# A change to a kernel

A Trainium2 kernel in raw Bass. Each change is traced through the code before it is run; then its result is given, and at the end why.

## The inputs

From the reference program:

~~~python
D_MODEL = 1024
BATCH = 1
SEQ = 512
DEPTH = 1
EPS = 1e-6
NEG = -1e30
A_HEADS = 8
A_KV_HEADS = 2
A_HEAD_DIM = 64
WINDOW = 128
BLOCK = 128
N_BUCKETS = 32
MAX_DISTANCE = 128
B_HEADS = 8
Q_LORA = 384
KV_LORA = 256
NOPE_DIM = 64
ROPE_DIM = 32
V_DIM = 64
ROPE_THETA = 10000.0
A_WIDTH = A_HEADS * A_HEAD_DIM
B_WIDTH = B_HEADS * V_DIM
MIX_WIDTH = A_WIDTH + B_WIDTH
IN_SPLITS = (A_WIDTH, A_KV_HEADS * A_HEAD_DIM, A_KV_HEADS * A_HEAD_DIM, Q_LORA, KV_LORA, ROPE_DIM)
IN_WIDTH = sum(IN_SPLITS)
N_EXPERTS = 16
EXPERT_FF = 1024
CAPACITY_FACTOR = 2
GRID_W = 64
CTX_LEN = 256
N_MIXERS = 2
A_HEADS_2 = 4
A_DK = 128
A_DV = 256
N_DIR = 2
CHUNK = 64
D_FF = 2816
A_PROJ = 2 * A_HEADS_2 * A_DK + A_HEADS_2 * A_DV + D_MODEL + 2 * N_DIR * A_HEADS_2
N_A = sum(1 for i in range(DEPTH) if i % N_MIXERS == 0)
N_B = DEPTH - N_A
_drawn_inputs = setup_inputs
def setup_inputs(seed=0):
    out = dict(first_inputs(seed))
    for name, value in second_inputs(seed + 1).items():
        if name != "x":
            out[name + "_2"] = value
    return out
def setup_inputs(seed=0):
    import zlib
    import numpy as np
    out = dict(_drawn_inputs(seed))
    spreads = {}
    factors = {'a_sink': 8.0,
     'b_mod_2': 3.183,
     'g_mix_2': 3.853,
     'g_ffn_2': 5.35,
     'a_head_gain_2': 8.0,
     'f_b_conv_2': 8.0}
    for name, (base, spread) in spreads.items():
        noise = np.random.default_rng([zlib.crc32(name.encode()), seed]).standard_normal(out[name].shape)
        drawn = base * np.exp(spread * noise) if base else spread * noise
        out[name] = __import__('jax').numpy.asarray(drawn.astype(out[name].dtype))
    for name, factor in factors.items():
        out[name] = (out[name] * factor).astype(out[name].dtype)
    return out
~~~

## The kernel

This version passes the check below. Parts that the changes do not touch are left out, as marked.

~~~python
from contextlib import ExitStack
import math
import numpy as np
import concourse.bass as bass
from concourse import mybir
F32 = mybir.dt.float32
F32R = mybir.dt.float32r
ALU = mybir.AluOpType
ACT = mybir.ActivationFunctionType
AX = mybir.AxisListType
P = 128
S = 512
D = 1024
NT = S // P
KD = D // P
# ... lines 16 to 21 left out
ZCH = 480
# ... lines 23 to 38 left out
XR = 24576
# ... lines 40 to 42 left out
QKV = 43136
SPARE = 51328
WORDS = 53190
SHARED = {
# ... lines 47 to 57 left out
    "act_front": "warm csil xT_h wi_h z_a zsqA zsqC stA_s stC_s zc qT_a kz",
# ... lines 59 to 68 left out
    "dve_front": "xT_l wi_l z_d zqk qT_d cT",
# ... lines 70 to 90 left out
    def inc(self, name, key=0, by=1):
        shared = SEM_OF.get(name, name)
        self.count[shared] = self.count.get(shared, 0) + by
        self.here[name, key] = self.count[shared]
        return self.sem(name), by
    def at(self, name, key=0):
        return self.sem(name), self.value(name, key)
# ... lines 98 to 123 left out
def program(nc, I, out, known):
# ... lines 125 to 129 left out
    with ctx:
        M = Marks(nc, ctx, known)
        inc, at = M.inc, M.at
# ... lines 133 to 136 left out
        R_LOW = place("r_low", 0, 12288, F32R)
        R_MID = place("r_mid", 12288, 12288, F32R)
# ... lines 139 to 141 left out
        RAW = place("raw", 0, 12288, F32)
        CONV = place("conv", SPARE, 3 * S, F32)
        PS = ctx.enter_context(nc.psum_tensor("ps", [P, 8 * HALF], F32))
# ... lines 145 to 154 left out
        def bank(b, n=HALF):
            return PS[:, b * HALF:b * HALF + n]
# ... lines 157 to 198 left out
        w_in, w_in_lo, w_in_hi = (view(v[:, 0:KD * 1440], KD) for v in (RAW, R_LOW, R_MID))
# ... lines 200 to 203 left out
        x_res = sb(XR, NT, D)
        xT_hi = [place(f"r_xhi{k}", T16 + k * S, S, F32R) for k in range(KD)]
        xT_lo = [place(f"r_xlo{k}", QKV + k * S, S, F32R) for k in range(KD)]
# ... lines 207 to 252 left out
        def expert_cols(c, kk, hf):
            s = ring_slot(c)
            if c < 2 * RINGN and s - s % 2 in BY_COLS:
                return cols_place(s)[:, 2 * kk + hf, :]
            return ring[s][:, kk, hf * HALF:(hf + 1) * HALF]
# ... lines 258 to 345 left out
        T_ACT = (2, 5, 7)
        yT_hi, yT_lo = ([R_MID[:, n * S:(n + 1) * S] for n in at_] for at_ in ((0, 1, 2, 3, 5, 6, 7, 8), (4, 13, 14, 15, 9, 10, 11, 12)))
        wo2_raw = [RAW[:, i * 4096:(i + 1) * 4096] for i in range(2)]
        wo2_lo = [R_LOW[:, i * 4096:(i + 1) * 4096] for i in range(2)]
        wo2_hi = [R_MID[:, 8192:12288], R_ACT[:, D:5 * D]]
        GROUP = 12
        PIECES = [("up", j) for j in range(6)] + [("down", j) for j in range(3)] \
            + [("up", j) for j in range(6, NF // 2)] + [("down", j) for j in range(3, 6)]
        def w_raw(q, o=0, n=4096):
            return RAW[:, (8 + q) % 3 * 4096 + o:(8 + q) % 3 * 4096 + o + n]
        def w_lo(q, o=0, n=4096):
            return R_LOW[:, (8 + q) % 3 * 4096 + o:(8 + q) % 3 * 4096 + o + n]
        def w_hi(q, o=0, n=4096):
            at_ = (Z - T16, 0)[q % 2] + o
            return R_TOP[:, at_:at_ + n]
        def piece_end(q):
            kind, j = PIECES[q]
            return ("pe_up", (2 * j + 1, 1)) if kind == "up" else ("pe_dn", (j, 3, 1))
        hF_hi = [R_MID[:, 8192 + k * S:8192 + (k + 1) * S] for k in range(KD)]
        hF_lo, hF_x = ([place(f"r_f{n}{k}", (QKV + 3072 + k * S, Z + 4096 + (k - 2) * S, MODROW + (k - 5) * S)[(k >= 2) + (k >= 5)],
                              S, dt)[:, :] for k in range(KD)] for n, dt in (("l", F32R), ("x", F32)))
        def g_at(f, part):
            n = 2 * (f % GROUP) + part
            return R_MID[:, n * S:(n + 1) * S] if n < 16 else R_ACT[:, D + (n - 16) * S:D + (n - 15) * S]
        def g_hi(f):
            return g_at(f, 0)
        def g_lo(f):
# ... lines 373 to 378 stand in the diff
        EXPERT_ORDER = [("g", 0), ("u", 0), ("g", 1), ("u", 1), ("y", 0), ("y", 1)]
        @block.tensor
        def _(pe):
            owner = {}
            turn = [0]
            def claim(b, *freed_by):
                for m in owner.get(b, ()):
                    pe.wait_ge(*at(*m))
                owner[b] = freed_by
                return b
            def nb(key, *freed_by, banks=8):
                b = turn[0] % banks
                turn[0] += 1
                bank_of[key] = claim(b, *freed_by)
                return b
            def split_product(o, a_hi, a_lo, b_hi, b_lo, first, last):
                pe.matmul(o, a_hi, b_hi, start=first, stop=False)
                pe.matmul(o, a_hi, b_lo, start=False, stop=False)
                return pe.matmul(o, a_lo, b_hi, start=False, stop=last)
            pe.wait_ge(*at("const_in"))
# ... lines 399 to 421 stand in the diff
                    pe.wait_ge(*at("vec_in", "last"))
                    pe.transpose(bank(nb("vec2", ("cols2", 0)), P), vrow[:, 1, :], ident).then_inc(*inc("pe_vec2"))
# ... lines 424 to 430 stand in the diff
                        claim(7, ("cols", 0))
                        pe.wait_ge(*at("vec1_in", "last"))
                        pe.transpose(bank(7, P), vrow[:, 0, :], ident).then_inc(*inc("pe_vec"))
                        claim(6, ("bvec", 0))
                        pe.wait_ge(*at("hot_in"))
# ... lines 436 to 442 stand in the diff
                        mm = split_product(bank(bank_of["z", t, c], ZCH), xT_hi[kk][:, tok], xT_lo[kk][:, tok],
# ... lines 444 to 449 stand in the diff
                for t in range(NT):
                    if j == 0:
                        pe.wait_ge(*at("zqk", t))
                    if j == 5:
                        pe.wait_ge(*at("zc", t))
                    src = zqk[:, t, j * P:(j + 1) * P] if j < 5 else zr[:, t, (j - 4) * P:(j - 3) * P]
                    tr = pe.transpose(bank(b)[:, t * P:(t + 1) * P], src, ident)
                tr.then_inc(*inc("pe_T", j))
            pe.wait_ge(*at("qT_d", 2))
            pe.wait_ge(*at("qT_a", 3))
            pe.wait_ge(*at("kz", 3))
            pe.wait_ge(*at("z_a", (3, 1)))
            def keys(n):
                return max(0, n - 1), min(NT - 1, n + 1)
            def a_scores(b):
                n, g = divmod(b, 2)
                lo, hi = keys(n)
                for i in range(4):
                    h = 4 * g + i
                    x = nb(("As", b, i), ("As", (b, i)), banks=5)
                    r = slice(64 * (h % 2), 64 * (h % 2) + 64)
                    pe.matmul(bank(x, (hi - lo + 1) * P), qTa[r, h // 2, n * P:(n + 1) * P],
                              kz[r, g, lo * P:(hi + 1) * P], start=True, stop=True).then_inc(*inc("pe_As", (b, i)))
            def mod_half(m):
                k, half = divmod(m, 2)
                pe.wait_ge(*at(f"w_mod{m % 5}", m))
                for j2 in range(6):
# ... lines 477 to 483 left out
            for r in range(3):
                claim(5 + r, ("modrow", r))
            pe.wait_ge(*at("csil"))
            for b in range(8):
# ... lines 488 to 494 left out
                for i in range(4):
                    x = nb(("At", b, i), ("ptA_" + "da"[i % 2], (b, i)), banks=5)
                    pe.wait_ge(*at("Ap", (b, i)))
                    for kk in range(nk):
                        tr = pe.transpose(bank(x)[:, kk * P:(kk + 1) * P], pA[:, 4 * (b % 2) + i, kk * P:(kk + 1) * P], ident)
                    tr.then_inc(*inc("pe_At", (b, i)))
                x = nb(("Ao", b), ("oTa", b), banks=5)
                for i0 in (0, 2):
                    for i in (i0, i0 + 1):
                        pe.wait_ge(*at("ptA_" + "da"[i % 2], (b, i)))
                    for kk in range(nk):
                        for i in (i0, i0 + 1):
                            o = PS[64 * (i % 2):64 * (i % 2) + 64, x * HALF + (i // 2) * P:x * HALF + (i // 2 + 1) * P]
                            mm = pe.matmul(o, zr[:, lo + kk, g * AD:(g + 1) * AD], ptA[:, i, kk * P:(kk + 1) * P],
                                           start=(kk == 0), stop=(kk == nk - 1), skip_group_check=True)
# ... lines 510 to 536 left out
            def fixed(b, key, *freed_by):
                bank_of[key] = claim(b, *freed_by)
# ... lines 539 to 559 left out
            def b_scores(u):
# ... lines 561 to 566 left out
                c = slice(n * P, (n + 1) * P)
                split_product(bank(x), q_hi[:, c], q_lo[:, c], k_hi, k_lo, True, True).then_inc(*inc("pe_Bs", u))
            def b_values(g):
                x = fixed(7, ("Bo", g), ("oTb", g))
                for kk in range(NT):
                    for e in range(2):
                        if kk == 0:
                            pe.wait_ge(*at("ptB", 4 * g + 2 * e + 1))
                        h = 2 * (g // 2) + e
                        mm = pe.matmul(PS[64 * e:64 * e + 64, x * HALF:x * HALF + 256], vb[:, kk, h * VD:(h + 1) * VD],
                                       pT[g % 2][e][:, kk, :], start=(kk == 0), stop=(kk == NT - 1), skip_group_check=True)
# ... lines 578 to 590 left out
            for u in range(32):
# ... lines 592 to 595 left out
                for kk in range(NT):
                    tr = pe.transpose(bank(x)[:, kk * P:(kk + 1) * P], pB[u % 4][:, kk * P:(kk + 1) * P], ident)
# ... lines 598 to 605 left out
            def out_product(t, part, hfs=(0, 1)):
                for hf in hfs:
                    x = nb(("wo", t, part, hf), ("x1", (t, part, hf)), banks=7)
                    tok, col = slice(t * P, (t + 1) * P), slice(hf * HALF, (hf + 1) * HALF)
                    for k in range(4 * part, 4 * part + 4):
# ... lines 611 to 613 left out
                        mm = split_product(bank(x), oT_hi[k][:, tok], oT_lo[k][:, tok], wo_hi[:, k, col], wo_lo[:, k, col],
                                           k == 4 * part, k == 4 * part + 3)
                    mm.then_inc(*inc("pe_wo", (t, part, hf)))
            def turn_context(ks):
                for tt in range(NCT):
                    pe.wait_ge(*at("xc", tt))
                for k in ks:
# ... lines 621 to 646 left out
            def turn_rows(t, khs=(0, 1)):
                for kh in khs:
                    x = nb(("h2T", t, kh), ("h2T_" + "ad"[kh], t), banks=7)
                    pe.wait_ge(*at("x1", (t, 1, kh)))
                    for k in range(4):
                        tr = pe.transpose(bank(x)[:, k * P:(k + 1) * P], x_res[:, t, (4 * kh + k) * P:(4 * kh + k + 1) * P], ident)
# ... lines 653 to 672 left out
            claim(7, ("lgw", 0))
# ... lines 674 to 707 left out
            def gather(i):
                pe.wait_ge(*at("x_onehot", i))
                for hf in range(2):
                    claim(6 + hf, ("x_xe_" + "da"[hf], i))
# ... lines 712 to 719 left out
            def gate_cols(i):
                claim(5, ("x_gcol", i))
# ... lines 722 to 724 left out
            def turn_xe(i):
                for j in range(2):
                    pe.wait_ge(*at("x_xe_" + "da"[j], i))
                    claim(6 + j, ("x_xT_" + "da"[j], i))
# ... lines 729 to 731 left out
            def turn_act(i, e):
                claim(3, ("x_aT", (i, e)))
# ... lines 734 to 737 left out
            def scatter(i, n):
# ... lines 739 to 744 left out
                b = claim(scatter_bank(i, n), ("x_add", (i, n)))
# ... lines 746 to 748 left out
            def weights(i, n, b, lhsT, adds=None):
                for ch in range(4):
# ... lines 751 to 755 left out
                    for kk in range(2):
                        k = 2 * ch + kk
                        if c == NCHUNK - 1:
                            pe.wait_ge(*at(f"w_last{kk}"))
                        for hf in range(2):
                            mm = pe.matmul(PS[64 * hf:64 * hf + 64, b * HALF:(b + 1) * HALF], lhsT(k),
                                           expert_cols(c, kk, hf),
# ... lines 763 to 767 left out
            def context_product(p):
                for tt in range(NCT):
                    claim(6 + tt, ("cxe", (p, tt)))
# ... lines 771 to 780 left out
            def context_gates():
                bank_of["pgc"] = claim(5, ("gpc", 0))
# ... lines 783 to 794 left out
            for i in range(PAIRS):
# ... lines 796 to 798 left out
                weights(i, 0, claim(0, ("x_sil", (i, 0))), tokens(0))
                if i == 0:
                    gate_cols(0)
                weights(i, 1, claim(1, ("x_act", (i, 0))), tokens(0), adds=0)
                if i >= CX_FROM:
                    context_product(i - CX_FROM)
                weights(i, 2, claim(2, ("x_sil", (i, 1))), tokens(1), adds=4)
                turn_act(i, 0)
                claim(4, ("x_GT", i))
                pe.wait_ge(*at("x_selcur", i))
                pe.matmul(bank(4), selcur, posr, start=True, stop=True).then_inc(*inc("x_pe_posb", i))
                weights(i, 3, claim(0, ("x_act", (i, 1))), tokens(1))
# ... lines 811 to 816 left out
                weights(i, 4, claim(1, ("x_ye_a", (i, 0)), ("x_ye_d", (i, 0))), hidden(0))
# ... lines 818 to 821 left out
                weights(i, 5, claim(2, ("x_ye_a", (i, 1)), ("x_ye_d", (i, 1))), hidden(1))
            pe.wait_ge(*at("x_GT", PAIRS - 1))
            claim(3, ("x_aT", (PAIRS - 1, 1)))
# ... lines 825 to 853 left out
            def first_keys():
# ... lines 855 to 857 left out
                for k in range(KD):
                    pe.wait_ge(*at("hT_h", k))
                    for h in range(2):
                        x, c = bank_of["kl", h], slice(h * P, (h + 1) * P)
# ... lines 862 to 898 left out
            def m_scores(h):
                x = nb(("Ms", h), ("W", (h, 1)))
                for n in range(NT):
                    c = slice(n * P, (n + 1) * P)
# ... lines 903 to 916 left out
            def m_values(h, n):
                u = 4 * h + n
                turn[0] += turn[0] % 2
                for d, freed in enumerate(("yf", "yb")):
                    x = nb(("Mo", u, d), (freed, u))
                    i = NT - 1 - n if d else n
                    c = slice(n * P, (n + 1) * P)
# ... lines 924 to 929 left out
            def wide_product(kind, j, tt, rows, t, parts):
# ... lines 931 to 933 left out
                hi, lo, c = rows[0], rows[1], slice(t * P, (t + 1) * P)
# ... lines 935 to 944 left out
            for m_, (kind, j) in enumerate(PROJ):
# ... lines 946 to 964 left out
                elif kind in "kq":
                    hi, lo, n = lat
                    for h in (2 * j, 2 * j + 1):
                        c = slice(h % 2 * P, (h % 2 + 1) * P)
# ... lines 969 to 1003 left out
            def first_half(part, ks, ts):
                w_h = view(wo2_hi[0], KD)
                for k in ks:
# ... lines 1007 to 1033 left out
            for ks in ((4, 5), (6, 7)):
                first_half("h", ks, range(NT))
                first_half("l", ks, range(NT))
# ... lines 1037 to 1039 left out
            for t in range(NT):
                x, c = bank_of["w2", 0, t], slice(t * P, (t + 1) * P)
# ... lines 1042 to 1054 left out
            for hf in (1,):
                pe.wait_ge(*at("w2lo", (hf, 1)))
                w_h, w_l = view(wo2_hi[hf], KD), view(wo2_lo[hf], KD)
                for t in range(NT):
# ... lines 1059 to 1061 left out
                    for k in range(KD):
                        c = slice(t * P, (t + 1) * P)
                        mm = split_product(bank(x), yT_hi[k][:, c], yT_lo[k][:, c], w_h[:, k, :], w_l[:, k, :], k == 0, k == KD - 1)
                    mm.then_inc(*inc("pe_w2", (hf, t)))
            def first_up(f, i, a):
# ... lines 1067 to 1070 left out
                o, cols = bank(bank_of[name])[:, 256 * a:256 * a + 256], slice(256 * a, 256 * a + 256)
                c = slice(256 * i + f * P, 256 * i + (f + 1) * P)
# ... lines 1073 to 1096 left out
            for q, (kind, j) in enumerate(PIECES):
# ... lines 1098 to 1105 left out
                elif kind == "up":
                    hi, lo = view(w_hi(q), KD), view(w_lo(q), KD)
                    for f in (2 * j, 2 * j + 1):
                        for i, freed in enumerate(("cv", "gm")):
                            x = nb((("gate", "val")[i], f), (freed, f))
                            c = slice(256 * i + (f % 2) * P, 256 * i + (f % 2 + 1) * P)
# ... lines 1112 to 1124 left out
        def rotate(eng, buf, x1, x2, tabs, shape, name, key):
            n = int(np.prod(shape))
            tt = [buf[:, j * n:(j + 1) * n].rearrange("p (a c) -> p a c", a=shape[0]) for j in range(4)]
            for j, x in enumerate((x1, x2, x1, x2)):
                a = eng.tensor_tensor(tt[j], x, tabs[j], ALU.mult)
            a.then_inc(*inc(name + "_t", key))
            eng.wait_ge(*at(name + "_t", key))
            eng.tensor_tensor(x1, tt[0], tt[1], ALU.subtract)
            return eng.tensor_tensor(x2, tt[2], tt[3], ALU.add)
        @block.scalar
        def _(eng):
            act_ = nc.scalar.activation
            def copy(o, i_, scale=1.0, bias=0.0):
                return act_(o, i_, ACT.Identity, bias=bias, scale=scale)
            v1 = vrow[:, 0, :]
            eng.wait_ge(*at("vrow0"))
            def rows(dst, r, name, n):
                eng.dma_start(dst[r:r + n, :], I[name].rearrange("a (r c) -> (a r) c", c=P)).then_inc(*inc("vec1_in", "last", 16))
            eng.dma_start(v1[C_LN1:C_LN1 + 8, :], I["ln1_g"].rearrange("a (r c) -> (a r) c", c=P)).then_inc(*inc("ln1_in", 0, 16))
            rows(v1, C_CQ, "cq_norm_g", 3)
            rows(v1, C_CKV, "ckv_norm_g", 2)
            rows(v1, C_OA, "out_a_g", 4)
            rows(v1, C_OB, "out_b_g", 4)
            rows(v1, C_GMIX, "g_mix_2", 8)
            rows(v1, C_GFFN, "g_ffn_2", 8)
            rows(v1, C_BMOD, "b_mod_2", 48)
            rows(v1, C_C, "c_2", 8)
            eng.dma_start(v1[C_CC:C_CC + 8, :], I["c_ctx_2"].rearrange("(r c) -> r c", c=P)).then_inc(*inc("vec1_in", "last", 16))
# ... lines 1153 to 1159 stand in the diff
                if t:
# ... lines 1161 to 1183 stand in the diff
                a = act_(csil[:, :, v], col1[:, C_C + 8 * v:C_C + 8 * v + 8], ACT.Silu)
            a.then_inc(*inc("csil"))
            eng.wait_ge(*at("rs1e"))
            act_(rs[:, 0:4], rs[:, 0:4], ACT.Sqrt).then_inc(*inc("rs1s"))
            eng.wait_ge(*at("rs1"))
            for t in range(NT):
                eng.wait_ge(*at("pe_z", (t, 1)))
                b = bank(bank_of["z", t, 1])
                copy(zqk[:, t, ZCH:QKW], b[:, 0:QKW - ZCH], scale=rs[:, t:t + 1])
                copy(zr[:, t, 0:2 * ZCH - QKW], b[:, QKW - ZCH:ZCH], scale=rs[:, t:t + 1]).then_inc(*inc("z_a", (t, 1)))
                eng.wait_ge(*at("z_d", (t, 0)))
                eng.wait_ge(*at("z_a", (t, 1)))
                if t == 0:
                    eng.wait_ge(*at("ssq1", 3))
                act_(zsq[:, t, :], zqk[:, t, :], ACT.Square, scale=AD ** -0.5).then_inc(*inc("zsqA", t))
                eng.wait_ge(*at("stA_e", t))
                act_(st[:, t, 0:10], st[:, t, 0:10], ACT.Sqrt).then_inc(*inc("stA_s", t))
                eng.wait_ge(*at("z_d", (t, 2)))
                if t:
                    eng.wait_ge(*at("zsqC", t - 1))
                act_(junk[:, 0:CQ], zr[:, t, 128:512], ACT.Square, scale=CQ ** -0.5, accum_out=st[:, t, 10:11])
                act_(junk[:, CQ:CQ + CKV], zr[:, t, 512:768], ACT.Square, scale=CKV ** -0.5, accum_out=st[:, t, 11:12])
                act_(junk[:, 640:672], zr[:, t, 768:800], ACT.Square, scale=ROPE ** -0.5,
                     accum_out=st[:, t, 12:13]).then_inc(*inc("zsqC", t))
                eng.wait_ge(*at("stC_e", t))
                act_(st[:, t, 10:13], st[:, t, 10:13], ACT.Sqrt).then_inc(*inc("stC_s", t))
                eng.wait_ge(*at("stC_r", t))
# ... lines 1211 to 1280 left out
            def b_q(h):
                if h >= 4:
                    eng.wait_ge(*at("pe_Bs", 8 * (h // 2 - 2) + 7))
                for j, (name, col) in enumerate((("qh", qcolB[0:BW, :]), ("kh", col2[0:BW, C_BKN:C_BKN + 1]))):
                    eng.wait_ge(*at("pe_bT", (h, j)))
                    x = bank_of["bT", h, j]
                    copy(qkT_hi[h % 4][j], PS[0:BW, x * HALF:(x + 1) * HALF], scale=col).then_inc(*inc(name, h))
# ... lines 1288 to 1352 left out
            def context_cols(ks):
                for k in ks:
# ... lines 1355 to 1358 left out
            for t in range(NT):
# ... lines 1360 to 1362 left out
                for hf in range(2):
# ... lines 1364 to 1369 left out
                    act_(junk2[:, hf * HALF:(hf + 1) * HALF], x_res[:, t, hf * HALF:(hf + 1) * HALF], ACT.Square,
# ... lines 1371 to 1426 left out
            for i in range(PAIRS):
# ... lines 1428 to 1459 left out
                for hf, done in enumerate(("x_ye_a", "x_ye_d")):
                    s_ = slice(hf * HALF, (hf + 1) * HALF)
# ... lines 1462 to 1469 left out
            for t in range(NT):
# ... lines 1471 to 1473 left out
                act_(sb(T16, D), x_res[:, t, :], ACT.Square, accum_out=ssq[:, 8 + t:9 + t]).then_inc(*inc("ssq3", t))
                if t == 1:
                    eng.wait_ge(*at("rs3", 0))
                    copy(xn[:, 0, :], x_res[:, 0, :], scale=rs[:, 8:9]).then_inc(*inc("xn_a", 0))
# ... lines 1478 to 1480 left out
            copy(xn[:, NT - 1, HALF:D], x_res[:, NT - 1, HALF:D], scale=rs[:, 11:12]).then_inc(*inc("xn_a", NT - 1))
# ... lines 1482 to 1493 left out
            def m_query_decay(h):
# ... lines 1495 to 1500 left out
                for d in range(2):
                    eng.wait_ge(*at("pe_mb", (h, d)))
                    for n in range(NT):
                        c = slice(n * P, (n + 1) * P)
# ... lines 1505 to 1586 left out
            def round_w2(i, half):
                eng.wait_ge(*at(f"w2_in{i}"))
                c = slice(half * 2048, (half + 1) * 2048)
# ... lines 1590 to 1593 left out
            for h in range(MH):
# ... lines 1595 to 1601 left out
                for n in range(NT):
# ... lines 1603 to 1608 left out
                    if h >= 2 and n == 0:
                        heads = slice(0, 2) if h == 2 else slice(2, 3)
# ... lines 1611 to 1640 left out
            def f_round(a):
                cols = slice(256 * a, 256 * a + 256)
# ... lines 1643 to 1645 left out
            for t in range(NT):
                eng.wait_ge(*at("x2", (1, t)))
                act_(xs[:, t, :], x_res[:, t, :], ACT.Square, accum_out=ssq[:, t:t + 1]).then_inc(*inc("ssq4", t))
# ... lines 1649 to 1667 left out
                    act_(conv[:, f % 3, :], conv[:, f % 3, :], ACT.Silu).then_inc(*inc("cs", f))
                    eng.wait_ge(*at("gm", f))
                    copy(g_hi(f), conv[:, f % 3, :]).then_inc(*inc("gh", f))
            for t in range(NT):
                for hf in range(2):
                    eng.wait_ge(*at("x3", (1, t, hf)))
                    act_(sb(QKV + 6144 + hf * HALF, HALF), x_res[:, t, hf * HALF:(hf + 1) * HALF], ACT.Square,
                         accum_out=ssq[:, 8 + 4 * hf + t:9 + 4 * hf + t]).then_inc(*inc("ssq5", (t, hf)))
                eng.wait_ge(*at("rs5e", t))
                act_(rs[:, 8 + t:9 + t], rs[:, 8 + t:9 + t], ACT.Sqrt).then_inc(*inc("rs5s", t))
                eng.wait_ge(*at("rs5", t))
                eng.wait_ge(*at("xg", t))
                copy(x_res[:, t, 0:HALF], x_res[:, t, 0:HALF], scale=rs[:, 8 + t:9 + t]).then_inc(*inc("fin_a", t))
                if t == NT - 1:
                    eng.wait_ge(*at("fin_a", t))
                    eng.dma_start(out.rearrange("a (t p) d -> p (a t) d", p=P)[:, t, 0:HALF], x_res[:, t, 0:HALF]).then_inc(*inc("out_a", 0, 16))
        @block.vector
        def _(eng):
            ve = nc.vector
            def mean_eps(o, i_, n):
                return ve.tensor_scalar(o, i_, 1.0 / n, EPS, ALU.mult, ALU.add)
            ve.memset(csil, 0.0).then_inc(*inc("csil0"))
            ve.memset(ones, 1.0).then_inc(*inc("ones"))
            eng.wait_ge(*at("pe_ln1"))
            ve.tensor_copy(col1[:, C_LN1:C_LN1 + 8], bank(0, 8)).then_inc(*inc("cols0"))
            eng.wait_ge(*at("cols0"))
            def x_rest(half, ks):
# ... lines 1695 to 1716 stand in the diff
            ve.reciprocal(rs[:, 0:4], rs[:, 0:4]).then_inc(*inc("rs1"))
            eng.wait_ge(*at("rs1"))
            for t in range(NT):
                if t == 2:
                    eng.wait_ge(*at("pe_vec2"))
                    ve.tensor_copy(col2, bank(bank_of["vec2"], P)).then_inc(*inc("cols2"))
                    eng.wait_ge(*at("cols2"))
                    ve.tensor_scalar(qcolA, col2[:, C_AQ:C_AQ + 1], AD ** -0.5, None, ALU.mult)
                    ve.tensor_scalar(qcolB, col2[:, C_BQN:C_BQN + 1], B_SCALE, None, ALU.mult)
                    eng.wait_ge(*at("rope_in"))
                    eng.wait_ge(*at("const_in"))
                    for tab, g in ((tabq, gq), (tabk, gk)):
                        for n, (f, half) in enumerate(((cosT, 0), (sinT, 1), (sinT, 0), (cosT, 1))):
                            ve.tensor_tensor(tab[:, n, :, :], f, g[:, half:half + 1, :].broadcast_to([P, NT, 16]), ALU.mult)
                    ve.tensor_scalar(nsink, sink, -1.0, None, ALU.mult).then_inc(*inc("qcols"))
                    eng.wait_ge(*at("qcols"))
                eng.wait_ge(*at("pe_z", (t, 0)))
                ve.tensor_scalar(zqk[:, t, 0:ZCH], bank(bank_of["z", t, 0], ZCH), rs[:, t:t + 1], None, ALU.mult).then_inc(*inc("z_d", (t, 0)))
                eng.wait_ge(*at("zsqA", t))
                ve.tensor_reduce(st[:, t, 0:10], zsq[:, t, :].rearrange("p (h d) -> p h d", d=AD), AX.X, ALU.add).then_inc(*inc("stA", t))
                eng.wait_ge(*at("stA", t))
                ve.tensor_scalar(st[:, t, 0:10], st[:, t, 0:10], EPS, None, ALU.add).then_inc(*inc("stA_e", t))
                eng.wait_ge(*at("stA_s", t))
                ve.reciprocal(st[:, t, 0:10], st[:, t, 0:10]).then_inc(*inc("stA_r", t))
                eng.wait_ge(*at("stA_r", t))
                v = zqk[:, t, :].rearrange("p (h d) -> p h d", d=AD)
                ve.tensor_tensor(v, v, st[:, t, 0:10].unsqueeze(2).broadcast_to([P, 10, AD]), ALU.mult).then_inc(*inc("zqk", t))
                eng.wait_ge(*at("pe_z", (t, 2)))
                ve.tensor_scalar(zr[:, t, 2 * ZCH - QKW:ZR], bank(bank_of["z", t, 2], ZCH), rs[:, t:t + 1], None, ALU.mult).then_inc(*inc("z_d", (t, 2)))
# ... lines 1746 to 1758 left out
            def a_soft1(b):
# ... lines 1760 to 1771 left out
                x = slice(4 * b, 4 * b + 4)
# ... lines 1773 to 1781 left out
            for b in range(8):
# ... lines 1783 to 1785 left out
                x = slice(4 * b, 4 * b + 4)
# ... lines 1787 to 1862 left out
            def b_rest(h):
                for j, (name, col) in enumerate((("q", qcolB[0:BW, :]), ("k", col2[0:BW, C_BKN:C_BKN + 1]))):
                    eng.wait_ge(*at(name + "h", h))
                    x = bank_of["bT", h, j]
                    ve.scalar_tensor_tensor(qkT_lo[h % 4][j], PS[0:BW, x * HALF:(x + 1) * HALF], col,
                                            qkT_hi[h % 4][j].bitcast(F32), ALU.mult, ALU.subtract).then_inc(*inc(name + "l_b", h))
# ... lines 1869 to 1871 left out
            def o_rest(k):
                eng.wait_ge(*at("oTh", k))
                ve.tensor_tensor(oT_lo[k], oT[:, k, :], oT_hi[k].bitcast(F32), ALU.subtract).then_inc(*inc("oTl", k))
            def wo_rest(k):
                eng.wait_ge(*at("woh", k))
                ve.tensor_tensor(wo_lo[:, k, :], w_o[:, k, :], wo_hi[:, k, :].bitcast(F32), ALU.subtract).then_inc(*inc("wol", k))
# ... lines 1878 to 1928 left out
            def h2_rest(t):
                eng.wait_ge(*at("h2hi", t))
                ve.tensor_tensor(h2lo[t][:, :], h2[:, t, :], h2hi[t][:, :].bitcast(F32), ALU.subtract).then_inc(*inc("h2lo", t))
            def x1_add(t, part, hf):
                o = x_res[:, t, hf * HALF:(hf + 1) * HALF]
# ... lines 1934 to 1941 left out
            for t in range(NT):
                c = slice(4 + t, 5 + t)
# ... lines 1944 to 1967 left out
                for hf in range(2):
                    s_ = slice(hf * HALF, (hf + 1) * HALF)
                    ve.scalar_tensor_tensor(h2[:, t, s_], x_res[:, t, s_], rs[:, c], g2row[:, s_], ALU.mult, ALU.mult).then_inc(*inc("h2", (t, hf)))
# ... lines 1971 to 1978 left out
            ve.tensor_tensor(tmp64, tmp64, sm4[:, 0:4].unsqueeze(2).broadcast_to([P, NT, 16]), ALU.subtract).then_inc(*inc("lgm"))
# ... lines 1980 to 2034 left out
            def add_rows(i, n):
                t, hf = divmod(n, 2)
                o = x_res[:, t, hf * HALF:(hf + 1) * HALF]
                eng.wait_ge(*at("x_pe_sc", (i, n)))
                ve.tensor_tensor(o, o, bank(scatter_bank(i, n)), ALU.add).then_inc(*inc("x_add", (i, n)))
            def context_rest(p):
                eng.wait_ge(*at("cx_wh", p))
                ve.tensor_tensor(cx_lo[:, :], cx_raw[:, :], cx_hi[:, :].bitcast(F32), ALU.subtract).then_inc(*inc("cx_wl", p))
# ... lines 2043 to 2047 left out
            for i in range(PAIRS):
                if i == CX_FROM:
                    eng.wait_ge(*at("cx_hh"))
                    ve.tensor_tensor(hc_lo[:, :], hc_x[:, :], hc_hi[:, :].bitcast(F32), ALU.subtract).then_inc(*inc("cx_hl"))
# ... lines 2052 to 2057 left out
                if i == PAIRS - 1:
                    eng.wait_ge(*at("wg_hi"))
                    ve.tensor_tensor(wg_lo, wg, wg_hi.bitcast(F32), ALU.subtract).then_inc(*inc("wg_lo"))
# ... lines 2061 to 2075 left out
                for hf in range(2):
                    s_ = slice(hf * HALF, (hf + 1) * HALF)
                    eng.wait_ge(*at("x_yhi", (i, hf)))
                    ve.scalar_tensor_tensor(yelo[:, s_], ye[:, s_], gcol[:, i % 2:i % 2 + 1], yehi[:, s_].bitcast(F32),
                                            ALU.mult, ALU.subtract).then_inc(*inc("x_ylo", (i, hf)))
# ... lines 2081 to 2088 left out
            def xn_rows(t):
# ... lines 2090 to 2095 left out
                ve.tensor_scalar(xn[:, t, 0:n], x_res[:, t, 0:n], rs[:, 8 + t:9 + t], None, ALU.mult).then_inc(*inc("xs", t))
            def rest_of_proj(n):
                eng.wait_ge(*at("phi", n))
                ve.tensor_tensor(p_lo(n), p_raw(n), p_hi(n).bitcast(F32), ALU.subtract).then_inc(*inc("plo", n))
# ... lines 2100 to 2113 left out
            def h_rest(k):
                eng.wait_ge(*at("hT_h", k))
                ve.tensor_tensor(hT_lo[k], hT_x[k], hT_hi[k].bitcast(F32), ALU.subtract).then_inc(*inc("hT_m", k))
# ... lines 2117 to 2140 left out
            def m_scans():
                eng.wait_ge(*at("gln"))
                ve.scalar_tensor_tensor(LF, LF, 0.0, TM, ALU.min, ALU.subtract).then_inc(*inc("lf"))
# ... lines 2144 to 2147 left out
                ve.tensor_tensor(CC, IT, BC, ALU.subtract).then_inc(*inc("cc"))
# ... lines 2149 to 2152 left out
            def m_rows():
                ends = TM[:, CTXN - 1:ALLN - P:P]
                steps = esA[0:36, 0:3]
                ve.tensor_tensor(steps, ends[:, 0:3], ends[:, 1:4], ALU.subtract).then_inc(*inc("Gr"))
# ... lines 2157 to 2160 left out
                fwd, bwd = slice(0, 4), slice(32, 36)
                ve.tensor_copy(Mn[fwd, :], gates[fwd, 2, CTXN:ALLN])
                ve.tensor_copy(Mn[bwd, :], gates[bwd, 2, CTXN:ALLN][:, ::-1]).then_inc(*inc("Mn", "last"))
                ve.tensor_scalar(gates[fwd, 0, 0:CTXN], gates[fwd, 4, 0:CTXN], gates[fwd, 2, CTXN - 1:CTXN], None, ALU.subtract)
                ve.tensor_scalar(gates[bwd, 0, 0:CTXN], gates[bwd, 4, 0:CTXN][:, ::-1], gates[bwd, 2, CTXN - 1:CTXN], None, ALU.subtract)
                for i in range(3):
                    lo, end, back = CTXN + i * P, CTXN + (i + 1) * P - 1, CTXN + (NT - 1 - i) * P
                    ve.tensor_scalar(gates[fwd, 0, lo:lo + P], gates[fwd, 4, lo:lo + P], gates[fwd, 2, end:end + 1], None, ALU.subtract)
                    ve.tensor_scalar(gates[bwd, 0, back:back + P], gates[bwd, 4, lo:lo + P][:, ::-1], gates[bwd, 2, end:end + 1], None, ALU.subtract)
# ... lines 2170 to 2174 left out
            def m_exponents(h):
# ... lines 2176 to 2179 left out
                for d in range(2):
                    eng.wait_ge(*at("bb", (h, d)))
                    ve.tensor_tensor(decay[h % 2][:, d, :].rearrange("p (n t) -> p n t", n=NT),
                                     ccol[:, :, d, h:h + 1].broadcast_to([P, NT, P]),
                                     bank(bank_of["mb", h, d]).rearrange("p (n t) -> p n t", n=NT), ALU.subtract).then_inc(*inc("dm", (h, d)))
# ... lines 2185 to 2197 left out
            for n, (kind, j) in enumerate(PROJ):
# ... lines 2199 to 2217 left out
                if (kind, j) == ("v", 3):
# ... lines 2219 to 2224 left out
                    ve.tensor_tensor(Mn_lo, Mn, Mn_hi.bitcast(F32), ALU.subtract).then_inc(*inc("cnl"))
# ... lines 2226 to 2260 left out
            def y_rest(k):
                eng.wait_ge(*at("yT_h", k))
                ve.scalar_tensor_tensor(yT_lo[k], bank(bank_of["yT", k]), col2[:, C_HG + k:C_HG + k + 1], yT_hi[k].bitcast(F32),
                                        ALU.mult, ALU.subtract).then_inc(*inc("yT_l", k))
            eng.wait_ge(*at("floor"))
            for h in range(MH):
# ... lines 2267 to 2269 left out
                heads = slice(0, 2) if h == 2 else slice(2, 3)
# ... lines 2271 to 2290 left out
            def rest_of_w2(i):
                for half in range(2):
                    c = slice(half * 2048, (half + 1) * 2048)
                    eng.wait_ge(*at("w2hi", (i, half)))
                    ve.tensor_tensor(wo2_lo[i][:, c], wo2_raw[i][:, c], wo2_hi[i][:, c].bitcast(F32), ALU.subtract).then_inc(*inc("w2lo", (i, half)))
# ... lines 2296 to 2311 left out
            def rest_of_piece(q):
                for half in range(2):
# ... lines 2314 to 2317 left out
                    ve.tensor_tensor(w_lo(q, o, 2048), w_raw(q, o, 2048), w_hi(q, o, 2048).bitcast(F32), ALU.subtract).then_inc(*inc("wlo", (q, half)))
            rest_of_piece(0)
            def gated_add(src, g, t, hf, name, key):
# ... lines 2321 to 2323 left out
                c = slice(hf * HALF, (hf + 1) * HALF)
                ve.tensor_tensor(conv[:, hf, :], src, ga_b[:, g, c], ALU.mult).then_inc(*inc(name + "m", key))
                eng.wait_ge(*at(name + "m", key))
                return ve.tensor_tensor(x_res[:, t, c], x_res[:, t, c], conv[:, hf, :], ALU.add)
# ... lines 2328 to 2333 left out
            def f_cols(a):
                cols = slice(256 * a, 256 * a + 256)
# ... lines 2336 to 2340 left out
                for k in range(1, KD, 2):
                    eng.wait_ge(*at("hh", (a, k)))
                    ve.tensor_tensor(hF_lo[k][:, cols], hF_x[k][:, cols], hF_hi[k][:, cols].bitcast(F32), ALU.subtract).then_inc(*inc("hm", (a, k)))
# ... lines 2344 to 2346 left out
            for hf in range(2):
                for t in range(NT):
                    eng.wait_ge(*at("pe_w2", (hf, t)))
                    gated_add(bank(bank_of["w2", hf, t]), 0, t, hf, "x2", (hf, t)).then_inc(*inc("x2", (hf, t)))
                    if hf == 1:
# ... lines 2352 to 2354 left out
                        row_scale("rs4", slice(t, t + 1))
                        ve.tensor_scalar(xs[:, t, :], x_res[:, t, :], rs[:, t:t + 1], None, ALU.mult).then_inc(*inc("xf", t))
            f_cols(1)
            for q, (kind, j) in enumerate(PIECES):
# ... lines 2359 to 2371 left out
                if (kind, j) in (("down", 2), ("down", 5)):
# ... lines 2373 to 2375 left out
                    for t in range(NT):
                        for hf in range(2):
                            eng.wait_ge(*at("pe_dn", (j, t, hf)))
                            gated_add(bank(bank_of["dn", group, t, hf]), 1, t, hf, "x3", (group, t, hf)).then_inc(*inc("x3", (group, t, hf)))
                            if group and hf == 0:
                                o = x_res[:, t, 0:HALF]
# ... lines 2382 to 2384 left out
                        if group:
                            c, o = slice(8 + t, 9 + t), x_res[:, t, HALF:D]
# ... lines 2387 to 2394 left out
        def _(eng):
# ... lines 2396 to 2432 left out
            eng.tensor_tensor(p_lo(0), p_raw(0), p_hi(0).bitcast(F32), ALU.subtract).then_inc(*inc("plo0"))
            for k in range(0, KD, 2):
                eng.wait_ge(*at("hT_h", k))
                eng.tensor_tensor(hT_lo[k], hT_x[k], hT_hi[k].bitcast(F32), ALU.subtract).then_inc(*inc("hT_l", k))
# ... lines 2437 to 2459 left out
                    eng.tensor_tensor(v, v, qTm[:, h, :], ALU.mult).then_inc(*inc("qs", (h, d)))
            eng.wait_ge(*at("acol"))
            eng.wait_ge(*at("kr", MH - 1))
            m_scaled_keys(0)
            eng.wait_ge(*at("ql", MH - 1))
            m_masks(0)
            m_scaled_queries(0)
            eng.wait_ge(*at("pe_o", (1, 3)))
            for h in range(1, MH):
                m_scaled_keys(h)
                m_masks(h)
                m_scaled_queries(h)
            for t in range(NT):
                v = ym[:, t, 3 * MDV:4 * MDV]
                eng.wait_ge(*at("ym", 12 + t))
                a = eng.tensor_tensor(v, v, osig[:, t, 3 * MDV:4 * MDV], ALU.mult)
            a.then_inc(*inc("yo"))
            for a in range(2):
                cols = slice(256 * a, 256 * a + 256)
                for k in range(0, KD, 2):
                    eng.wait_ge(*at("hh", (a, k)))
                    eng.tensor_tensor(hF_lo[k][:, cols], hF_x[k][:, cols], hF_hi[k][:, cols].bitcast(F32), ALU.subtract).then_inc(*inc("hl", (a, k)))
            for f in range(NF):
                eng.wait_ge(*at("gh", f))
                eng.tensor_tensor(g_lo(f), conv[:, f % 3, :], g_hi(f).bitcast(F32), ALU.subtract).then_inc(*inc("gl_lo", f))
        @block.sync
# ... lines 2486 to 2497 stand in the diff
            sp.wait_ge(*at("bvec_out"))
            sp.dma_start(bias, bass.AP(bvec_dram.tensor, P - 1, [[S - 1, P], [P * S, AH], [1, 384]])).then_inc(*inc("bias_in", 0, 16))
            wm = I["w_mod_2"].rearrange("a (k p) n -> p (a k) n", p=P)
            sp.wait_ge(*at("pe_z", (3, 2)))
            for m in range(16):
                if m == 14:
                    sp.dma_start(w_qb, I["w_qb"].rearrange("a (k p) n -> p (a k) n", p=P)).then_inc(*inc("w_qb", 0, 16))
                    sp.dma_start(w_kvb, I["w_kvb"].rearrange("a (k p) n -> p (a k) n", p=P)).then_inc(*inc("w_kvb", 0, 16))
                    sp.dma_start(wr, I["w_router"].rearrange("a (k p) n -> p (a k) n", p=P)).then_inc(*inc("wr_in", 0, 16))
                if m >= 5:
                    sp.wait_ge(*at("pe_mod", m - 5))
                sp.dma_start(w_mod[m % 5], wm[:, m // 2, (m % 2) * 3072:(m % 2 + 1) * 3072]).then_inc(*inc(f"w_mod{m % 5}", m, 16))
            sp.wait_ge(*at("pe_mod", 14))
            sp.dma_start(w_o, I["w_o"].rearrange("a (k p) n -> p (a k) n", p=P)).then_inc(*inc("w_o", 0, 16))
            experts = [I[n].rearrange("a e (c p j) f -> (a e) c p (j f)", p=P, j=4) for n in ("w_gate", "w_up", "w_down")]
            def expert_load(c, halves=None):
                kind, e = EXPERT_ORDER[c % 24 // 4]
                s = ring_slot(c)
                rows = experts["guy".index(kind)][c // 24 * 2 + e, c % 4 // 2]
                if RINGN <= c < 2 * RINGN or c == NCHUNK - 2:
                    for i in range(2):
                        sp.wait_ge(*at("x_used", ring_before(c + i)))
                        if c == NCHUNK - 2 and i == 1:
                            for kk in range(2):
                                sp.dma_start(sb(RING_AT[s + 1] + kk * D, D), rows[:, SLOT + kk * D:SLOT + (kk + 1) * D]).then_inc(*inc(f"w_last{kk}", 0, 16))
                        elif c < 2 * RINGN and s in BY_COLS:
# ... lines 2524 to 2538 left out
            sp.dma_start(x_res, xv).then_inc(*inc("x_again", 0, 16))
# ... lines 2540 to 2632 left out
            for t in range(NT):
# ... lines 2634 to 2637 left out
                sp.dma_start(ov[:, t, lo:D], x_res[:, t, lo:D]).then_inc(*inc("out", 0, 16))
# ... lines 2639 to 2641 left out
_INS = ["x", "rel_bias", "ln1_g", "w_in", "a_q_norm_g", "a_k_norm_g", "a_sink", "cq_norm_g", "w_qb", "ckv_norm_g",
# ... lines 2643 to 2658 left out
~~~

## The check

Each version is built for the chip and then run in the instruction-level simulator with its race detector on. The run must end, and the outputs must be finite and agree with the reference within bounds. A version can fail by a data race, a semaphore race, a deadlock, NaN or inf, wrong values, a read of memory that it has not written, or a refusal by the build. The simulator fills memory that was never written with NaN and refuses most reads of bytes that still belong to an earlier tile.

## Change 1, to the kernel above

~~~diff
--- before.py
+++ after.py
@@ -373,6 +373,8 @@
             return g_at(f, 1)
         block = ctx.enter_context(nc.Block())
         W_PART = [0, 1, 2, 3, 5, KD]
+        def xT_bank(half, k):
+            return 6 + k // 2 % 2 if half else 4 + k // 2
         def scatter_bank(i, n):
             return (4, 5, 6, 7, 0, 3, 4, 5)[n] if i == PAIRS - 1 else 4 + n % 4
         bank_of = {}
@@ -399,23 +401,22 @@
             pe.wait_ge(*at("ln1_in"))
             claim(0, ("cols0", 0))
             pe.transpose(bank(0, 8), vrow[0:8, 0, :], ident[0:8, 0:8]).then_inc(*inc("pe_ln1"))
-            for t in range(NT):
-                pe.wait_ge(*at(f"x_in{t}"))
+            def turn_x(t, ks):
                 half, odd = divmod(t, 2)
-                for k in range(KD):
-                    b = 4 * half + k // 2
+                for k in ks:
+                    b = xT_bank(half, k)
                     if not odd and k % 2 == 0:
                         claim(b, ("xT_l", (half, k)), ("xT_l", (half, k + 1)))
                     tr = pe.transpose(bank(b)[:, (k % 2) * 256 + odd * P:(k % 2) * 256 + (odd + 1) * P],
                                       x_res[:, t, k * P:(k + 1) * P], ident)
                     if odd:
                         tr.then_inc(*inc("pe_xT", (half, k)))
+            for t in range(2):
+                pe.wait_ge(*at(f"x_in{t}"))
+                turn_x(t, range(KD))
             def keep_busy(b, count):
                 for _ in range(count):
                     pe.matmul(bank(b), ident, x_res[:, 0, 0:HALF], start=True, stop=True)
-            claim(0, ("xT_l", (0, 0)), ("xT_l", (0, 1)))
-            pe.wait_ge(*at("xT_l", (0, 0)))
-            pe.wait_ge(*at("xT_l", (0, 1)))
             keep_busy(0, 2)
             for half in range(2):
                 if half:
@@ -424,7 +425,8 @@
                 for k in range(KD):
                     if half == 0:
                         pe.wait_ge(*at("xT_l", (0, k)))
-                        pe.wait_ge(*at("wi_l", k))
+                        if k:
+                            pe.wait_ge(*at("wi_l", (k, 0)))
                     if half == 1 and k == 0:
                         pe.wait_ge(*at("xT_l", (1, KD - 1)))
                     if half == 0 and k == 2:
@@ -436,7 +438,9 @@
                         pe.wait_ge(*at("relb_in"))
                         pe.matmul(PS[0:AH, 6 * HALF:7 * HALF], relb[0:32, :], hot[0:32, :], start=True, stop=True).then_inc(*inc("pe_bvec"))
                     for i in range(6):
-                        t, c, kk = (i // 3, i % 3, k) if half == 0 else (2 + k // 4, (6 * (k % 4) + i) // 8, (6 * k + i) % 8)
+                        t, c, kk = (i % 2, i // 2, k) if half == 0 else (2 + k // 4, (6 * (k % 4) + i) // 8, (6 * k + i) % 8)
+                        if half == 0 and k == 0 and t == 0:
+                            pe.wait_ge(*at("wi_l", (0, c)))
                         if kk == 0:
                             nb(("z", t, c), ("z_a" if c == 1 else "z_d", (t, c)))
                         tok, col = slice(t * P, (t + 1) * P), slice(c * ZCH, (c + 1) * ZCH)
@@ -444,6 +448,11 @@
                                            w_in_hi[:, kk, col], w_in_lo[:, kk, col], kk == 0, kk == KD - 1)
                         if kk == KD - 1:
                             mm.then_inc(*inc("pe_z", (t, c)))
+                    if half == 0 and k >= 4:
+                        for t in (2, 3):
+                            if k == 4:
+                                pe.wait_ge(*at(f"x_in{t}"))
+                            turn_x(t, (2 * k - 8, 2 * k - 7))
             for j in range(10):
                 freed = ("qT_" + "da"[j % 2], j) if j < 4 else ("kz", 3) if j == 4 else ("cT", j - 5)
                 b = nb(("T", j), freed)
@@ -1153,7 +1162,7 @@
             def x_turned(half, ks):
                 for k in ks:
                     eng.wait_ge(*at("pe_xT", (half, k | 1)))
-                    copy(xT_hi[k][:, half * 256:(half + 1) * 256], bank(4 * half + k // 2)[:, (k % 2) * 256:(k % 2 + 1) * 256],
+                    copy(xT_hi[k][:, half * 256:(half + 1) * 256], bank(xT_bank(half, k))[:, (k % 2) * 256:(k % 2 + 1) * 256],
                          scale=col1[:, C_LN1 + k:C_LN1 + k + 1]).then_inc(*inc("xT_h", (half, k)))
             def x_square(t):
                 eng.wait_ge(*at(f"x_in{t}"))
@@ -1161,23 +1170,35 @@
                     eng.wait_ge(*at("ssq1", t - 1))
                 act_(junk, x_res[:, t, :], ACT.Square, accum_out=ssq[:, t:t + 1]).then_inc(*inc("ssq1", t))
             def w_round(k):
+                if k == 0:
+                    for c in range(3):
+                        col = slice(c * ZCH, (c + 1) * ZCH)
+                        eng.wait_ge(*at(f"w_first{c}"))
+                        copy(w_in_hi[:, 0, col], w_in[:, 0, col]).then_inc(*inc("wi_h", (0, c)))
+                    return
                 if k in W_PART:
                     eng.wait_ge(*at(f"w_in{W_PART.index(k)}"))
-                copy(w_in_hi[:, k, :], w_in[:, k, :]).then_inc(*inc("wi_h", k))
+                copy(w_in_hi[:, k, :], w_in[:, k, :]).then_inc(*inc("wi_h", (k, 0)))
             eng.wait_ge(*at("ones"))
             copy(junk[:, 0:1], ones[:, 0:1]).then_inc(*inc("warm"))
             eng.wait_ge(*at("cols0"))
-            x_turned(0, range(KD))
+            x_turned(0, range(4))
             w_round(0)
-            x_turned(1, range(KD))
             eng.wait_ge(*at("warm"))
             for k in range(1, KD):
                 w_round(k)
-                if 2 <= k < 6:
-                    x_square(k - 2)
+                if k < 3:
+                    x_turned(0, (2 * k + 2, 2 * k + 3))
+                if k in (3, 4):
+                    x_square(k - 3)
                 if k == 5:
                     eng.wait_ge(*at("bvec"))
                     eng.dma_start(bvec_dram, bvec[0:AH, :].unsqueeze(1).broadcast_to([AH, P, S])).then_inc(*inc("bvec_out", 0, 16))
+            x_turned(1, range(2))
+            x_square(2)
+            x_turned(1, range(2, 4))
+            x_square(3)
+            x_turned(1, range(4, KD))
             eng.wait_ge(*at("csil0"))
             eng.wait_ge(*at("cols"))
             for v in range(2):
@@ -1695,22 +1716,27 @@
                 for k in ks:
                     eng.wait_ge(*at("xT_h", (half, k | 1)))
                     c = slice(half * 256, (half + 1) * 256)
-                    ve.scalar_tensor_tensor(xT_lo[k][:, c], bank(4 * half + k // 2)[:, (k % 2) * 256:(k % 2 + 1) * 256],
+                    ve.scalar_tensor_tensor(xT_lo[k][:, c], bank(xT_bank(half, k))[:, (k % 2) * 256:(k % 2 + 1) * 256],
                                             col1[:, C_LN1 + k:C_LN1 + k + 1], xT_hi[k][:, c].bitcast(F32),
                                             ALU.mult, ALU.subtract).then_inc(*inc("xT_l", (half, k)))
             def w_rest(k):
-                eng.wait_ge(*at("wi_h", k))
-                ve.tensor_tensor(w_in_lo[:, k, :], w_in[:, k, :], w_in_hi[:, k, :].bitcast(F32), ALU.subtract).then_inc(*inc("wi_l", k))
-            x_rest(0, range(KD))
+                for c in range(1 if k else 3):
+                    col = slice(0, 3 * ZCH) if k else slice(c * ZCH, (c + 1) * ZCH)
+                    eng.wait_ge(*at("wi_h", (k, c)))
+                    ve.tensor_tensor(w_in_lo[:, k, col], w_in[:, k, col], w_in_hi[:, k, col].bitcast(F32),
+                                     ALU.subtract).then_inc(*inc("wi_l", (k, c)))
+            x_rest(0, range(4))
             w_rest(0)
-            x_rest(1, range(KD))
             for k in range(1, KD):
                 w_rest(k)
+                if k < 3:
+                    x_rest(0, (2 * k + 2, 2 * k + 3))
                 if k == 3:
                     eng.wait_ge(*at("pe_vec"))
                     ve.tensor_copy(col1[:, 8:P], bank(7)[:, 8:P]).then_inc(*inc("cols"))
                     eng.wait_ge(*at("pe_bvec"))
                     ve.tensor_tensor(bvec[0:AH, :], bank(6)[0:AH, :], outside[0:AH, :], ALU.add).then_inc(*inc("bvec"))
+            x_rest(1, range(KD))
             eng.wait_ge(*at("ssq1", 3))
             mean_eps(rs[:, 0:4], ssq[:, 0:4], D).then_inc(*inc("rs1e"))
             eng.wait_ge(*at("rs1s"))
@@ -2486,12 +2512,18 @@
         def _(sp):
             sp.dma_start(SB[:, PERS:PERS + P + CAP + 1 + 128], I["const_a"]).then_inc(*inc("const_in", 0, 16))
             xv = I["x"].rearrange("a (t p) d -> p (a t) d", p=P)
-            for t in range(NT):
+            for t in range(2):
                 sp.dma_start(x_res[:, t, :], xv[:, t, :]).then_inc(*inc(f"x_in{t}", 0, 16))
             wv = I["w_in"].rearrange("a (k p) n -> p (a k) n", p=P)
-            for j in range(5):
+            for c in range(3):
+                col = slice(c * ZCH, (c + 1) * ZCH)
+                sp.dma_start(w_in[:, 0, col], wv[:, 0, col]).then_inc(*inc(f"w_first{c}", 0, 16))
+            for j in range(1, 5):
                 k = slice(W_PART[j], W_PART[j + 1])
                 sp.dma_start(w_in[:, k, :], wv[:, k, :]).then_inc(*inc(f"w_in{j}", 0, 16))
+                if j == 3:
+                    for t in (2, 3):
+                        sp.dma_start(x_res[:, t, :], xv[:, t, :]).then_inc(*inc(f"x_in{t}", 0, 16))
                 if j == 1:
                     sp.dma_start(modrow[0:32, 0:2, :].rearrange("p a b -> p (a b)"), I["const_b"][0:32, :]).then_inc(*inc("hot_in", 0, 16))
                     sp.dma_start(relb[0:32, :], I["rel_bias"]).then_inc(*inc("relb_in", 0, 16))
~~~

### Trace

1. Hunks in order.
- `xT_bank(half, k)` is new: half 0 gives banks 4..7, half 1 gives 6 or 7.
- PE front: the turning loop becomes `turn_x`, called for t = 0, 1 only. The `claim(0, ...)` and the two `xT_l` waits in front of `keep_busy(0, 2)` are removed.
- PE half loop: `wi_l` keys become `(k, c)`, the z order for half 0 becomes `(i % 2, i // 2, k)`, and turns of t = 2, 3 are added at k >= 4.
- ACT: `x_turned` reads through `xT_bank`, `w_round(0)` splits into three 480-column copies, and the order changes.
- DVE: `x_rest` and `w_rest` change likewise, and half 1 moves after the k loop.
- SP: x rows 2, 3 load after w_in part 3, and w_in row 0 loads in three pieces on `w_first0..2`.

2. The bank map. Half 0: k = 0,1 -> 4; 2,3 -> 5; 4,5 -> 6; 6,7 -> 7. Half 1: k = 0,1 -> 6; 2,3 -> 7; 4,5 -> 6; 6,7 -> 7. The old map `4 * half + k // 2` gave half 0 banks 0..3. Bank 0 is therefore no longer a turning bank. Which waits went with its use?

3. Bank 0 at the front. PE does `claim(0, ("cols0", 0))` and then `pe.transpose(bank(0, 8), ...)`, incrementing `pe_ln1`. The claim sets `owner[0] = (("cols0", 0),)`; a later claim of bank 0 emits the wait on `cols0`. DVE answers with `eng.wait_ge(*at("pe_ln1"))` and `ve.tensor_copy(col1[:, C_LN1:C_LN1 + 8], bank(0, 8))`, incrementing `cols0`. So DVE reads bank 0, columns 0..7, on all 128 partitions.
Before the change, the first turn (t = 0, k = 0) claimed bank 0 and waited for `cols0`, and the deleted `claim(0, ...)` came after that.

4. What does PE do to bank 0 next in the new code? After `pe_ln1` it waits for `x_in0`, runs `turn_x(0, range(8))`, which claims 4, 5, 6, 7 (none has an owner, so no wait is emitted), waits for `x_in1`, and runs `turn_x(1, ...)`, which claims nothing since `odd` is 1. Then `keep_busy(0, 2)` issues `pe.matmul(bank(b), ident, x_res[:, 0, 0:HALF], start=True, stop=True)` twice. That function calls no `claim`. It writes all 512 columns of bank 0 on all 128 partitions, the eight columns DVE reads included.

5. Does another path order DVE's copy before that matmul? The PE waits so far are `const_in`, `ln1_in`, `x_in0` and `x_in1`. The first, third and fourth are increments of DMAs that SP issues at its start, and the printed SP lines before them contain no wait on DVE. `ln1_in` comes from an ACT DMA issued before any use of `cols0`. None is downstream of `cols0`. PE's first wait on DVE work is `pe.wait_ge(*at("xT_l", (0, k)))` inside the half loop, after `keep_busy`. So the read and the overwrite are unordered: DVE waits on `pe_ln1`, but nothing holds PE until `cols0`. Sixteen transposes and two DMA loads make a natural delay, which is timing and not an order. The Trainium skill's page on PSUM asks for semaphore guards by bank and quadrant, and says that a TensorE write beside a VectorE read there is a collision with no arbitration. This stays open as a race.

6. The remaining places, first the z banks in half 0. `nb` at k = 0 hands out (0,0)->0, (1,0)->1, (0,1)->2, (1,1)->3, (0,2)->4, (1,2)->5. Bank 0's claim here does emit the `cols0` wait, but after `keep_busy`. Banks 4 and 5 wait for `xT_l` (0,0..3), which DVE makes in `x_rest(0, range(4))` before `w_rest(0)`. No cycle.

7. Does k = 2 hang? `claim(7, ("cols", 0))` waits for `xT_l` (0,6), (0,7), made at DVE's k = 2 step after ACT's `x_turned(0, (6, 7))` at its k = 2. Both need only `pe_xT` of t = 1 and the weight loads. `claim(6, ("bvec", 0))` needs (0,4), (0,5), made at k = 1. DVE waits for `pe_vec` at k = 3, which PE signals at its k = 2. This runs through.

8. Turns of half 1. At PE k = 4, `claim(6, ...)` waits for `bvec`, which DVE makes at its k = 3. At k = 5, `claim(7, ...)` waits for `cols`. At k = 6, bank 6 waits for `xT_l` (1,0), (1,1). ACT reaches `x_turned(1, range(2))` after w_round(7), needing `pe_xT` (1,1) from PE's k = 4, and DVE follows after w_rest(7). At k = 7, bank 7 waits for (1,2), (1,3), behind `x_square(2)`, which needs `x_in2`. ACT's k = 5 wait on `bvec` depends only on PE's k = 2. No cycle appears, and each bank's second use follows its DVE reader, which itself followed ACT's read.

9. Half 1 products. `vec2` takes turn 6, bank 6, and waits for `xT_l` (1,4), (1,5). (2,0) takes bank 7 after (1,6), (1,7). Then banks 0..4 wait for `z_d` (0,0), `z_d` (1,0), `z_a` (0,1), `z_a` (1,1), `z_d` (0,2), all evacuations of t = 0, 1, whose `pe_z` fire at k = 7 of half 0. The printed ACT and DVE loops reach them; lines 1746 to 1758 are left out.

10. Loads and keys. Row 0 arrives by `w_first0..2`, columns 0..479, 480..959, 960..1439; ACT waits for each before its copy, DVE waits for `wi_h` (0,c), and PE waits for `wi_l` (0,c) when t = 0, with t = 1 right behind it. For k >= 1, `W_PART.index` gives 1, 2, 3, 4 at k = 1, 2, 3, 5, matching the loads `j = 1..4`. k = 4 is covered by the wait at 3. `x_in2`, `x_in3` are waited for by PE at k = 4 and by `x_square`. No unwritten read is found.

11. Weighing. The fault is in step 5: `keep_busy(0, 2)` overwrites bank 0 with no order after DVE's `tensor_copy` of `bank(0, 8)`, because the turns moved off bank 0 and the claim that carried the `cols0` wait was deleted. The missing order holds on every schedule, so a race detector should report it near the start. Nothing else traced fails. The forecast is a data race on PSUM bank 0.

Verdict before the run: it fails with a data race (chance of passing: 4 in 100).

### Result

The version failed with a data race.

~~~text
PsumBankConflict: PSUM bank conflict (core 0): PE WRITE(ps) and the earlier DVE READ(ps) both use PSUM bank 0, partitions 0-31, and nothing orders them: the earlier instruction is DVE instruction #3 and engine PE is only synchronized with DVE instructions through #0.
Prior Instruction I-8755 : DVE TensorCopy wait:S[pe_front]>=1 out=[dt.float32@sb_set+28993:[[53190, 128], [1, 8]]] in=[dt.float32@ps_set:[[4096, 128], [1, 8]]]  update:S[dve_setup]++1
Current Instruction I-176 :  PE Matmult out=[dt.float32@ps_set:[[4096, 128], [1, 512]]] in=[dt.float32@sb_set+24576:[[53190, 128], [1, 512]], dt.float32@sb_set+28672:[[53190, 128], [1, 128]]] start_tensor_calc=True stop_tensor_calc=True tile_size=(128, 128) tile_position=(0, 0) 
~~~

## Trying a fix

Step 5 already found this: the earlier DVE instruction #3 is the `bank(0, 8)` copy, and PE, synchronized with DVE only through #0, overwrites bank 0 in `keep_busy(0, 2)`. The repair can supply the `cols0` wait; a claim there does so and keeps the new order.

~~~diff
--- before.py
+++ after.py
@@ -418,4 +418,5 @@
                 for _ in range(count):
                     pe.matmul(bank(b), ident, x_res[:, 0, 0:HALF], start=True, stop=True)
+            claim(0)
             keep_busy(0, 2)
             for half in range(2):
~~~

`claim(0)` emits the wait on `cols0` before the first busy matmul. DVE needs only `pe_ln1` and its own memsets for that copy, so no cycle arises. The claim leaves bank 0 without an owner, which suits the later z claim. What remains is a second fault further on, such as the reuse of banks 6 and 7 or a left-out line that relied on the old order; the printed orders hold, so passing is likely. Chance of passing: 88 in 100.

The patched version passed the check.

The pass confirms the missing order and shows no second fault behind it. The patch cures the race with one wait and adds no more order than needed: the first kernel already held PE for `cols0` before its turns, and here only `keep_busy` and what follows wait. The turns on banks 4 to 7 stay ahead of it, so no part of the change is given up. The patched version was not run on a chip.

## Why change 1 failed

The message reports two accesses, by PE and DVE, to one PSUM bank and quadrant that nothing orders. Before the change, the claim of bank 0 for the turn t = 0, k = 0 emitted the `cols0` wait that covered `keep_busy`. The Trainium skill's PSUM page says a collision is not arbitrated and can return wrong data, so a chip is exposed if the two overlap. If the matmul lands before the copy, DVE copies the matmul's product in place of the `ln1_g` columns. Neither case was tried on a chip.

The trace in hindsight. The forecast was right, and steps 4 and 5 decided it. Step 11 is wrong on one point: the claim that emitted the `cols0` wait was that of the turn t = 0, k = 0, which now falls on bank 4. The deleted `claim(0, ...)` emitted waits on `xT_l`. Those waits also came after DVE's copy, so they too had ordered `keep_busy`. Recounted: sixteen turns at the front (8 for each of t = 0, 1) on banks 4 to 7, `vec2` on bank 6, then z banks 7, 0, 1, 2, 3, 4; all agree with the trace. Step 9 leans on left-out lines and says so. The result bears out step 5's statement that the natural delay is timing and not an order. The patched version adds only `claim(0)`, and its pass agrees with steps 6 to 10, under the simulator only.

To carry over. When a change moves PSUM work to other banks or deletes a claim or a wait, check each remaining write to the old bank that makes no claim of its own, and find which wait now orders it after the last reader.
